# A change to a kernel

A Trainium2 kernel in raw Bass for eight cores. Each change is traced through the code before it is run; then its result is given, and at the end why.

## The inputs

From the reference program:

~~~python
D_MODEL = 1024
BATCH = 8
SEQ = 2048
DEPTH = 1
DEC_BATCH = 128
DEC_SEQ = 8
PAST_LEN = 16384
PAGE_SIZE = 128
D_A = D_MODEL
D_B = D_MODEL
K_A = 3
K_B = 31
PLE_DIM = 256
EPS = 1e-6
LN_EPS = 1e-5
SPLITS = [D_A, 2 * D_A, 3 * D_A, 4 * D_A,
          4 * D_A + D_B, 4 * D_A + 2 * D_B, 4 * D_A + 3 * D_B,
          4 * D_A + 3 * D_B + D_MODEL]
D_IN = 4 * D_A + 3 * D_B + 2 * D_MODEL
kernel_name = "hybrid_shortconv_conformer_conv_decoder_step"
def setup_inputs(seed: int = 0) -> dict:
    key = jax.random.key(seed)
    ks = jax.random.split(key, 24)
    f32 = jnp.float32
    def nrm(k, shape, scale):
        return jax.random.normal(k, shape, f32) * scale
    return {
        "x_prompt": nrm(ks[0], (BATCH, SEQ, D_MODEL), 1.0),
        "x_sample": nrm(ks[1], (DEC_BATCH, DEC_SEQ, D_MODEL), 1.0),
        "state_conv_a": nrm(ks[2], (DEPTH, DEC_BATCH, K_A - 1, D_A), 1.0),
        "state_conv_b": nrm(ks[3], (DEPTH, DEC_BATCH, K_B - 1, D_B), 0.5),
        "p_prompt": nrm(ks[4], (DEPTH, BATCH, SEQ, PLE_DIM), 1.0),
        "p_sample": nrm(ks[5], (DEPTH, DEC_BATCH, DEC_SEQ, PLE_DIM), 1.0),
        "g_mix": 1.0 + nrm(ks[6], (DEPTH, D_MODEL), 0.02),
        "w_in": nrm(ks[7], (DEPTH, D_MODEL, D_IN), D_MODEL ** -0.5),
        "w_conv_a": nrm(ks[8], (DEPTH, K_A, D_A), K_A ** -0.5),
        "w_out_a": nrm(ks[9], (DEPTH, D_A, D_MODEL), D_A ** -0.5),
        "w_conv_b": nrm(ks[10], (DEPTH, K_B, D_B), K_B ** -0.5),
        "b_conv_b": nrm(ks[11], (DEPTH, D_B), 0.02),
        "ln_g": 1.0 + nrm(ks[12], (DEPTH, D_B), 0.02),
        "ln_b": nrm(ks[13], (DEPTH, D_B), 0.02),
        "w_out_b": nrm(ks[14], (DEPTH, D_B, D_MODEL), D_B ** -0.5),
        "w_o": nrm(ks[15], (DEPTH, D_MODEL, D_MODEL), D_MODEL ** -0.5),
        "w_pe": nrm(ks[16], (DEPTH, PLE_DIM, D_MODEL), PLE_DIM ** -0.5),
        "g_ple": 1.0 + nrm(ks[17], (DEPTH, D_MODEL), 0.02),
        "w_pg": nrm(ks[18], (DEPTH, D_MODEL, D_MODEL), D_MODEL ** -0.5),
        "g_final": 1.0 + nrm(ks[19], (D_MODEL,), 0.02),
    }
~~~

## The kernel

This version passes the check below. Parts that the changes do not touch are left out, as marked.

~~~python
import contextlib
import numpy as np
import concourse.bass as bass
import concourse.mybir as mybir
from concourse.bass_utils import run_bass_kernel_spmd
F32 = mybir.dt.float32
BF16 = mybir.dt.bfloat16
AF = mybir.ActivationFunctionType
ALU = mybir.AluOpType
D = 1024
NCH = 8
EPS = 1e-6
LN_EPS = 1e-5
NTOK = 2176
NTB = 1152
V_GMIX, V_GPLE, V_BCONV, V_BCONVS, V_LNG, V_LNB = 0, 8, 16, 24, 32, 40
V_WCA = 48
V_MA, V_MB = 72, 73
NV = 74
# ... lines 20 to 23 left out
NP = 512
# ... lines 25 to 37 left out
class Sched:
# ... lines 39 to 45 left out
    def add(self, eng, fn, reads=(), writes=(), dma=None):
        idx = len(self.ops)
        chan = eng if dma is None else ("dma", dma)
        writes = list(writes)
# ... lines 50 to 77 left out
        self.ops.append(dict(eng=eng, chan=chan, fn=fn, deps=keep, dma=dma, seq=seq,
                             signal=dma is not None))
# ... lines 80 to 82 left out
    def emit(self, final_wait_eng="sp"):
# ... lines 84 to 94 left out
        with contextlib.ExitStack() as st:
# ... lines 96 to 106 left out
            def run(engname, e):
                waited = {}
                for o in ops:
# ... lines 110 to 123 left out
                    if o["signal"]:
                        ins.then_inc(sems[o["chan"]], 16 if o["dma"] is not None else 1)
# ... lines 126 to 130 left out
            def _(e):
                run("pe", e)
            @block.scalar
            def _(e):
                run("act", e)
            @block.vector
            def _(e):
                run("dve", e)
            @block.gpsimd
            def _(e):
                run("pool", e)
            @block.sync
            def _(e):
# ... lines 144 to 147 left out
    def add(self, eng, fn, reads=(), writes=(), dma=None):
        return 0
def build_program():
# ... lines 151 to 176 left out
    lnd = [nc.dram_tensor(f"lnd{i}", [2, 2 * NP * b["wb"] // b["pb"]], F32).ap() for i, b in enumerate(BLOCKS)]
    wpgd = nc.dram_tensor("wpgd", [NCH, 128, D], BF16).ap()
    vsd = nc.dram_tensor("vsd", [NCH, 2, 128, WS], BF16).ap()
    with contextlib.ExitStack() as st:
        def sb(name, shape, dt):
            return st.enter_context(nc.sbuf_tensor("t_" + name, shape, dt))
        idb = sb("idb", [128, 128], BF16)
        onesf = sb("onesf", [128, 128], F32)
        vecs = sb("vecs", [128, NV], F32)
# ... lines 186 to 188 left out
        hista = sb("hista", [128, NCH, 32], F32)
        halo_s = sb("halo_s", [128, NCH, 2], F32)
        uT = sb("uT", [128, NCH, NTB], BF16)
# ... lines 192 to 194 left out
        NRING = 14
# ... lines 196 to 202 left out
        wpg_t = regb[:, 2 * D + 2 * NTB:(NCH + 2) * D + 2 * NTB].rearrange("p (k m) -> p k m", m=D)
# ... lines 204 to 210 left out
        gmix = vta.bitcast(F32)[:, 0:D]
        vt = [t[:, :, HV:WP] for t in vtf]
        vts = [vta[:, 4 * WP + 2 * WS * i:4 * WP + 2 * WS * (i + 1)].rearrange("p (s w) -> p s w", s=2)
               for i in range(2)]
        wdif = [[vta[:, 1536 * i + 512 * q:1536 * i + 512 * q + 512] for q in range(3)] for i in range(2)]
        sexts = sb("sexts", [128, 2, 80], F32)[:]
        NXS = 4
        xsa = sb("xs", [128, NXS * D], F32)
        xs = [xsa[:, D * i:D * i + D] for i in range(NXS)]
        SEXT0 = 6 * D
        mis = sb("mis", [128, SEXT0 + 4 * (1 + NP)], BF16)
        xn, xb = [[mis[:, 2 * D * q + D * i:2 * D * q + D * i + D] for i in range(2)] for q in range(2)]
        u2Ts = [mis[:, 4 * D + D * i:4 * D + D * i + D].rearrange("p (k t) -> p k t", t=128) for i in range(2)]
# ... lines 224 to 230 stand in the diff
        msq = sb("msq", [128, 64], F32)
        rsd = sb("rsd", [128, 64], F32)
        TW = 6 * D
        tmp = sb("tmp", [128, TW], F32)
        junk = tmp.bitcast(BF16)[:, 2 * TW - D:2 * TW]
        accs = sb("accs", [128, NTB], F32)
        accq = sb("accq", [128, NTB], F32)
        tas = [reg[:, NTB * i:NTB * (i + 1)] for i in range(NTA)] + [accs, accq]
        tan = [f"ta{i}" for i in range(NTA)] + ["accs", "accq"]
        vkeeps = [sb(f"vkeep{i}", [128, 2, 64], F32)[:] for i in range(3)]
        skeep = sb("skeep", [128, NCH, 34], F32)
        ps = st.enter_context(nc.psum_tensor("ps", [128, 8, 512], F32))
        psb = ps.bitcast(BF16)
        spans = {}
        def span(nm, region, a, b):
            spans.setdefault(nm, []).append((region, a, b))
        for i in range(NTA):
            span(f"ta{i}", "reg", 4 * NTB * i, 4 * NTB * (i + 1))
        for i in range(2):
            for q in range(8):
                span(f"R{i}_{q}", f"reg", 2 * RP * i, 2 * RP * (i + 1))
                span(f"Rs{i}_{q}", f"reg", 4 * RP + 2 * RS * i, 4 * RP + 2 * RS * (i + 1))
        for k in range(NCH):
            span(f"wpg{k}", "reg", 4 * D + 4 * NTB + 2 * D * k, 4 * D + 4 * NTB + 2 * D * (k + 1))
# ... lines 255 to 259 left out
        for k in range(NCH):
# ... lines 261 to 264 left out
            for u in range(2):
                span(f"ya{k}_{u}", f"y{k}", 0, 1)
            span(f"m{k}", f"y{k}", 0, 1)
            if k == 0:
                span("fz", "y0", 0, 1)
        for b in BLOCKS:
            w = 2 * b["wb"]
            for i in range(TW // w):
                span(f"tmp{w}_{i}", "tmp", w * i, w * i + w)
        for i, nm in enumerate(("A0", "A1", "B0", "B1")):
            for k in (2 * i, 2 * i + 1):
                span(nm, f"c{k}", 0, 2048)
        for i in range(2):
            span(f"xn{i}", "mis", 2 * D * i, 2 * D * i + 2 * D)
            span(f"xb{i}", "mis", 4 * D + 2 * D * i, 4 * D + 2 * D * i + 2 * D)
            span(f"u2T{i}", "mis", 8 * D + 2 * D * i, 8 * D + 2 * D * i + 2 * D)
            for h in range(2):
                span(f"xbh{i}{h}", "mis", 4 * D + 2 * D * i + D * h, 4 * D + 2 * D * i + D * h + D)
                span(f"u2h{i}{h}", "mis", 8 * D + 2 * D * i + D * h, 8 * D + 2 * D * i + D * h + D)
        for nm in ("sexth", "sext_0", "sext_1"):
            span(nm, "mis", 2 * SEXT0, 2 * SEXT0 + 8 * (1 + NP))
        for i, b in enumerate(BLOCKS):
            h = NP * b["wb"] // b["pb"]
            for q in range(3):
# ... lines 289 to 295 stand in the diff
            hw = NP * b["wb"] // b["pb"]
            for i in range((NXS * D - XT0) // hw):
                span(f"xt{hw}_{i}", "xsr", 4 * (XT0 + hw * i), 4 * (XT0 + hw * (i + 1)))
            if f"tmp{hw}_0" not in spans:
                for i in range(TW // hw):
                    span(f"tmp{hw}_{i}", "tmp", hw * i, hw * i + hw)
        span("junk", "tmp", TW - D // 2, TW)
        for i in range(2):
            for nm in (f"vt{i}_0", f"vt{i}_1", f"vt{i}z"):
                span(nm, "vt", 0, 8 * WP)
            for nm in (f"vts{i}h", f"vts{i}_0", f"vts{i}_1"):
                span(nm, "vt", 8 * WP + 4 * WS * i, 8 * WP + 4 * WS * (i + 1))
            for q in range(3):
                span(f"wd{i}{q}", "vt", 3072 * i + 1024 * q, 3072 * i + 1024 * q + 1024)
        span("gmix", "vt", 0, 4 * D)
        def meet(a, b):
            return any(r == q and a0 < b1 and b0 < a1 for r, a0, a1 in spans[a] for q, b0, b1 in spans[b])
        def kind(a):
            return a.split("_")[0] if a[:3] == "tmp" else a[:3].rstrip("0123456789_")
        for i in range(2):
            for h in range(2):
                span(f"Ah{i}{h}", f"c{2 * i + h}", 0, 2048)
                span(f"Bh{i}{h}", f"c{4 + 2 * i + h}", 0, 2048)
        alias = {a: [b for b in spans if kind(a) != kind(b) and meet(a, b)] for a in spans}
        def go(S, plan):
# ... lines 321 to 323 left out
            def palloc():
                p = pairs[pair_ctr[0] % len(pairs)]
                pair_ctr[0] += 1
                return 2 * p
            def pres(b):
                return [f"ps{b}", f"ps{b + 1}"]
            tmp_st = dict(k=0, w=0)
            def talloc():
                w = tmp_st["w"]
                k = tmp_st["k"] % (TW // w)
                tmp_st["k"] += 1
                return tmp[:, w * k:w * k + w], f"tmp{w}_{k}"
            BORDER = [7, 0, 1, 2, 3, 4, 5, 6]
            WL = plan or []
# ... lines 338 to 343 left out
            def pump(maxn=4):
                n = 0
                while n < maxn and wst["nl"] < len(WL) and wst["nl"] - NRING < wst["nd"]:
# ... lines 347 to 350 left out
                    src = wsrc(WL[t])
                    S.add("pool", lambda e, k=k, src=src: e.dma_start(out=ring[k][:, :], in_=src),
                          writes=[f"ring{k}"], dma=f"ring{k}")
            def wuse(nm, j, c0=0):
                t = len(used)
                used.append((nm, c0, j))
                if plan:
                    assert WL[t] == (nm, c0, j)
                    if t >= wst["nl"]:
                        pump(NRING)
                    assert t < wst["nl"] and t - NRING < wst["nd"]
                return t
# ... lines 363 to 377 left out
            def rms_stats(src_ap, src_res, half=False, sink=None):
                sap, sres = sink or (junk, "junk")
# ... lines 380 to 395 left out
            def sample_hist(j):
                S.add("pool", lambda e: e.dma_start(
                    out=vts[j % 2][:, :, 0:240], in_=sb_d[128 * j:128 * j + 128, :, :]),
                    writes=[f"vts{j % 2}h"], dma=f"vts{j % 2}")
# ... lines 400 to 458 left out
            def fill(nf):
# ... lines 460 to 462 left out
            def last_weights(nm, ks):
                t, src = {"wo": (wo_t, w_o), "wpe": (wpe_t, w_pe)}[nm]
# ... lines 465 to 520 left out
            def do_block(bi, blk):
                wb, pb = blk["wb"], blk["pb"]
                sw = wb - pb
                nb = NP // pb
                U = nb
# ... lines 526 to 531 left out
                nt = len(tiles)
# ... lines 533 to 541 left out
                def u_res(k, c0):
                    return [f"uT{t}" for t in range(c0 // 128, (c0 + wb + 127) // 128)]
                def pp(b):
                    return ps[:, b:b + 2, 0:wb]
                def rng(t, u):
                    return t[:, uw * u:uw * u + uw]
                def two(t):
                    return t[:, 0:uw].rearrange("p (s n) -> p s n", s=2)
                def proj(k_, u, src=None, res=None):
                    b = palloc()
                    mm8(b, k_, uT if src is None else src, u_res if res is None else res, u)
                    return b
                def pcols(a):
                    return a[:, :, 0:pb]
                def scols(a):
                    return a[:, :, pb:wb]
                def pph(a, u):
                    return a if U == 1 else a[:, u, :].rearrange("p (s n) -> p s n", s=2)
                def use_pairs(*p):
                    pairs[:] = p
                    pair_ctr[0] = 0
                pend_taps, pend_sums, pend_fin = [], [], []
                def flush(work):
                    while work:
                        work.pop(0)()
                def s2_proj(j):
                    kv, kg = wcol(4, j), wcol(5, j)
                    for u in range(U):
                        s2_unit(j, u, kv, kg)
                        if u == U - 1:
                            wdone(2)
                        if pend_taps:
                            pend_taps.pop(0)()
                    s2_out(j)
                def s2_unit(j, u, kv, kg):
# ... lines 577 to 587 stand in the diff
                        reads=pres(bv) + [tgr], writes=[f"vt{v}_{u}"])
                    if sw:
                        S.add("dve", lambda e, bv=bv, tg=tg, u=u: e.scalar_tensor_tensor(
                            out=vts[v][:, u, 240:304].rearrange("p (s n) -> p s n", s=2), in0=scols(two(tg)), scalar=1.0,
                            in1=scols(pp(bv)), op0=ALU.add, op1=ALU.mult),
                            reads=pres(bv) + [tgr], writes=[f"vts{v}_{u}"])
                        S.add("dve", lambda e, bv=bv, tg=tg, u=u: e.scalar_tensor_tensor(
                            out=vkeep[:, u, :].rearrange("p (s n) -> p s n", s=2), in0=scols(two(tg)), scalar=1.0,
                            in1=scols(pp(bv)), op0=ALU.add, op1=ALU.mult),
                            reads=pres(bv) + [tgr], writes=[f"{vn}{u}"])
                    if last:
                        S.add("dve", lambda e, bv=bv, tg=tg: e.scalar_tensor_tensor(
                            out=vkeep[:, :, 0:15], in0=two(tg)[:, :, NP - 15:NP], scalar=1.0,
                            in1=pp(bv)[:, :, NP - 15:NP], op0=ALU.add, op1=ALU.mult),
                            reads=pres(bv) + [tgr], writes=[f"{vn}{u}"])
                def s2_out(j):
                    v, vkeep, vn = j % 2, vkeeps[j % 3], f"vkeep{j % 3}_"
                    vres = [f"vt{v}_{u}" for u in range(U)]
                    kres = [f"{vn}{u}" for u in range(U)]
                    h0 = HV if bi else 0
                    S.add("sp", lambda e: e.dma_start(out=vd[bi][j, :, :, h0:].rearrange("s p w -> p s w"),
# ... lines 609 to 641 left out
                def s2_conv(j):
                    for _ in s2_conv_g(j):
                        pass
# ... lines 645 to 717 left out
                def ln_stats():
# ... lines 719 to 727 left out
                    tm, tv, ts = lt[0][:, 0:w], lt[0][:, w:2 * w], lt[0][:, 2 * w:4 * w]
                    tmr, tvr, tsr = lt[1][0] + "m", lt[1][0], lt[1][1]
# ... lines 730 to 754 left out
                def s3_chunk(j):
                    flush(pend_taps)
                    S.add("pool", lambda e: e.tensor_copy(out=sext[:, :, 0:1], in_=halo_s[:, j, :].unsqueeze(2)),
                          reads=[f"halo_s{j}"], writes=["sexth"])
                    if sw:
                        S.add("pool", lambda e: e.tensor_copy(
                            out=sexts[:, :, 0:16], in_=hista[:, j, :].rearrange("p (s w) -> p s w", s=2)),
                            reads=["hista"], writes=["sextsh"])
                    kh, kc = wcol(2, j), wcol(1, j)
                    for u in range(U):
                        s3_s(u, proj(kh, u), proj(kc, u))
                        if pend_sums:
                            pend_sums.pop(0)()
                    wdone(2)
                    if U == 1 and pend_sums:
                        pend_sums.pop(0)()
                    ts = [s3_taps(j, u) for u in range(U)] if j == NCH - 1 else None
                    kz, kb = wcol(3, j), wcol(0, j)
                    zs = [s3_z(u, proj(kz, u), proj(kb, u)) for u in range(U)]
                    wdone(2)
                    for u in range(U):
                        if ts is None:
                            pend_taps.append(lambda u=u: s3_gate(j, u, s3_taps(j, u), zs[u]))
                        else:
                            s3_gate(j, u, ts[u], zs[u])
# ... lines 780 to 789 stand in the diff
                    t, r = t0 or talloc()
                    t2 = two(t)
                    parts = [("", "h", pcols, sext[:, :, 0:NP], sext[:, :, 1:1 + NP])]
                    if sw:
                        parts.append(("s", "sh", scols, sexts[:, :, 0:64], sexts[:, :, 16:80]))
                    for (q, qh, cols, prev, cur) in parts:
                        rres = [f"sext{q}_{i}" for i in range(U)] + [f"sext{qh}", "vecs"]
                        o, rq = cols(t2), r + q
                        if t0 is None:
                            S.add("dve", lambda e, o=o, prev=prev: e.tensor_scalar(
                                out=o, in0=pph(prev, u), scalar1=wt[0], scalar2=None, op0=ALU.mult),
                                reads=rres, writes=[rq])
                        for p in ((0, 1) if U == 1 else (u,)):
                            src = prev[:, 1, :] if p == 0 else cur[:, 0, :]
                            if U == 1:
                                oo = o[:, p, :]
                            else:
                                oo, src = o, src.rearrange("p (s n) -> p s n", s=2)
                            S.add("dve", lambda e, oo=oo, src=src: e.scalar_tensor_tensor(
                                out=oo, in0=src, scalar=wt[1], in1=oo, op0=ALU.mult, op1=ALU.add),
                                reads=rres + [rq], writes=[rq])
                        S.add("dve", lambda e, o=o, cur=cur: e.scalar_tensor_tensor(
                            out=o, in0=pph(cur, u), scalar=wt[2], in1=o, op0=ALU.mult, op1=ALU.add),
                            reads=rres + [rq], writes=[rq])
                    return t2, r
                def s3_gate(j, u, t, z):
                    t2, r = t
                    S.add("dve", lambda e: e.tensor_tensor(
                        out=yaT[:, j, uw * u:uw * u + uw].rearrange("p (s n) -> p s n", s=2), in0=t2,
                        in1=two(z[0]), op=ALU.mult),
                        reads=[r, r + "s", z[1]], writes=[f"ya{j}_{u}", r, r + "s"])
                def s3_keep(j):
                    sres = [f"sext_{u}" for u in range(U)]
# ... lines 823 to 832 left out
                def s3_s(u, bh, bc):
                    th, thr = talloc()
                    S.add("act", lambda e: e.activation(out=two(th), in_=pp(bh), func=AF.Copy),
                          reads=pres(bh), writes=[thr])
                    S.add("dve", lambda e: e.tensor_tensor(out=pph(sext[:, :, 1:1 + NP], u), in0=pcols(pp(bc)),
                                                           in1=pcols(two(th)), op=ALU.mult),
                          reads=pres(bc) + [thr], writes=[f"sext_{u}"])
                    if sw:
                        S.add("dve", lambda e: e.tensor_tensor(out=pph(sexts[:, :, 16:80], u), in0=scols(pp(bc)),
                                                               in1=scols(two(th)), op=ALU.mult),
                              reads=pres(bc) + [thr], writes=[f"sexts_{u}"])
                def s3_z(u, bz, bb):
                    tz, tzr = talloc()
                    S.add("act", lambda e: e.activation(out=two(tz), in_=pp(bz), func=AF.Silu),
                          reads=pres(bz), writes=[tzr])
                    S.add("dve", lambda e: e.tensor_tensor(out=two(tz), in0=pp(bb), in1=two(tz), op=ALU.mult),
                          reads=pres(bb) + [tzr], writes=[tzr])
                    return tz, tzr
                hf = n
                own = [(tmp[:, hf * i:hf * i + 2 * hf], [f"tmp{hf}_{i}", f"tmp{hf}_{i + 1}"], 0)
                       for i in range(0, TW // hf - 1, 2)]
                ext = [(xsa[:, XT0 + hf * i:XT0 + hf * i + 2 * hf], [f"xt{hf}_{i}", f"xt{hf}_{i + 1}"], 1)
                       for i in range(0, (NXS * D - XT0) // hf - 1, 2)]
                pool = ext + own
                pst = dict(ext=True)
                def tget(stay=None):
                    ok = [i for i, t in enumerate(pool) if not (stay and t[2])]
                    return pool.pop(([i for i in ok if pool[i][2] == (stay is False)] or ok)[0])
                def tput(t):
                    if pst["ext"] or not t[2]:
                        pool.append(t)
                def tu(t, u):
                    return t[0][:, uw * u:uw * u + uw], t[1][u:u + 1] if U == 2 else t[1]
                def th(t, h, s):
# ... lines 867 to 880 stand in the diff
                    ca, cb = c0 if type(c0) is tuple else (c0, c0)
                    ta, tb = wuse("in", ja, ca), wuse("in", jb, cb)
                    ka, kb = ta % NRING, tb % NRING
                    i = gbuf[0] % 2
                    gbuf[0] += 1
                    d = (wdifx if ca != cb else wdif)[i]
                    ra, rb, rd = f"ring{ka}", f"ring{kb}", [f"w{'x' if ca != cb else 'd'}{i}{q}" for q in range(3)]
                    A, B = ring[ka], ring[kb]
                    for o, a, b, rs, w in ((d[0], B[:, 0:512], A[:, 0:512], [ra, rb], rd[0]),
                                           (d[1], B[:, 512:D], d[0], [rb, rd[0]], rd[1]),
                                           (B[:, 0:512], B[:, 512:D], B[:, 0:512], [rb], rb),
                                           (d[2], A[:, 512:D], d[1], [ra, rd[1]], rd[2])):
                        S.add("dve", lambda e, o=o, a=a, b=b: e.tensor_tensor(out=o, in0=a, in1=b, op=ALU.subtract),
                              reads=rs, writes=[w])
                    gw[c0, ja] = (ta, tb, ka, kb, d, rd)
                def ures(lo, hi):
                    return [f"uT{t}" for t in range(lo // 128, (hi + 127) // 128)]
                def g_pair(c0, ja, jb, evac, fill, mid):
                    ga, gb = tget(c0 == 8 or ja == 7), tget(c0 == 8 or jb == 7)
                    g_core((c0, ja), lambda s: th(gb, 1, s),
                           lambda w, h, s, src, sres: evac(*th((ga, gb)[w], h, s), src, sres), fill, mid)
                    return ga, gb
                def g_core(key, last_, evac, fill, mid, order=(1, 0)):
                    ta, tb, ka, kb, d, rd = gw.pop(key)
                    A, B, ra, rb = ring[ka], ring[kb], [f"ring{ka}"], [f"ring{kb}"]
                    X, C, Y = 0, 1, 2
                    def pt(b):
                        return ps[:, b, 0:wb]
                    def sub(s):
                        r1 = ures(wb * s, wb * s + wb)
                        r2 = ures(hf + wb * s, hf + wb * s + wb)
                        def prod(b, w, wr, src, sr, first):
                            for k in range(4):
                                S.add("pe", lambda e, k=k: e.matmul(
                                    pt(b), lhsT=w[:, 128 * k:128 * k + 128], rhs=src(k), start=first and k == 0,
                                    stop=k == 3, skip_group_check=True), reads=wr + sr, writes=[f"ps{b}"])
                        def ut(k0, c0_):
                            return lambda k: uT[:, k0 + k, c0_:c0_ + wb]
                        def su(q):
                            return lambda k: us[q][:, k, wb * s:wb * s + wb]
                        def copy(out, b, w):
                            S.add("act", lambda e: e.activation(out=out, in_=pt(b), func=AF.Copy),
                                  reads=[f"ps{b}"], writes=w)
                        v22, r22 = last_(s)
                        def plus(out, w):
                            S.add("dve", lambda e: e.tensor_tensor(out=out, in0=pt(X), in1=v22, op=ALU.add),
# ... lines 927 to 945 stand in the diff
                        for w in order:
                            evac(w, 1, s, *((v22, []) if w else (pt(C), [f"ps{C}"])))
                        fill()
                    for s in range(U):
                        sub(s)
# ... lines 951 to 1000 stand in the diff
                          reads=sres + ores, writes=ores)
                def halves(t_, src, res, u, b):
                    k_ = t_ % NRING
                    for si in range(2):
                        c0 = uw * u + wb * si
                        for q in range(2):
                            for k in range(4 * q, 4 * q + 4):
                                S.add("pe", lambda e, k=k, si=si, c0=c0: e.matmul(
                                    ps[:, b + si, 0:wb], lhsT=ring[k_][:, 128 * k:128 * k + 128],
                                    rhs=src[:, k, c0:c0 + wb], start=(k == 0), stop=(k == NCH - 1)),
                                    reads=[f"ring{k_}"] + res(k, c0), writes=[f"ps{b + si}"])
                            if (si, q) != (1, 1):
                                yield
                held = {}
                zs = [(j, u) for j in range(NCH) for u in range(U)]
                def cres(j, u):
                    return [f"c{j}_{u}"] if U == 2 else [f"c{j}_0", f"c{j}_1"]
# ... lines 1018 to 1025 left out
                def z_silu(i):
                    if i < len(zs):
                        j, u = zs[i]
                        c, r = rng(cbuf[:, j], u), cres(j, u)
                        S.add("act", lambda e: e.activation(out=c, in_=c, func=AF.Silu,
                                                            scale=vcol(V_LNG, j), bias=vcol(V_LNB, j)),
                              reads=r + ["vecs"], writes=r)
                def z_part(j, u):
# ... lines 1034 to 1036 left out
                    t_ = held["z", j]
# ... lines 1038 to 1060 left out
                tg, tah = {}, {}
                def gate_plain(j):
                    t_ = wuse("in", j, 7)
# ... lines 1064 to 1072 left out
                def gate_gen(j):
                    t_ = wuse("in", j, 7)
                    g = tget(False)
                    b = palloc()
                    yield from halves(t_, uT, u_res, 0, b)
                    o, r = tu(g, 0)
                    S.add("act", lambda e: e.activation(out=two(o), in_=pp(b), func=AF.Tanh, scale=0.5),
                          reads=pres(b), writes=r)
                    wfree(t_)
                    tg["a", j] = g
                def o_part(br, j, u):
                    src, sres = (yaT, "ya") if br == "a" else (cbufb, "yb")
# ... lines 1085 to 1089 left out
                    t_, g = held[br, j], tg[br, j]
# ... lines 1091 to 1150 left out
                def gates(br, c0, ja, jb, *parts, mids=()):
# ... lines 1152 to 1156 left out
                    def mid(end):
                        for _ in range(len(todo) if end else 1):
                            if todo:
                                todo.pop(0)()
# ... lines 1161 to 1201 left out
                def s6_B(ti):
                    sl = ti % 2
                    b = palloc()
                    for h in range(2):
# ... lines 1206 to 1210 left out
                        src = psb[:, b + h, 0:512].rearrange("p (k t) -> p k t", t=128)
# ... lines 1212 to 1217 left out
                def s6_C(ti, split=False):
                    sl = ti % 2
                    be, bg = palloc(), palloc()
                    if ti < nt - 1:
                        be, bg = bg, be
# ... lines 1223 to 1238 left out
                    if split:
                        for h in range(2):
                            S.add("act", lambda e, h=h: e.activation(out=B2[:, h], in_=ps[:, bg + h, :], func=AF.Tanh,
                                                                     scale=rs2_ap),
# ... lines 1243 to 1273 left out
                def s6_last(ti):
# ... lines 1275 to 1279 left out
                    for h in range(2):
                        rb = f"Bh{sl}{h}"
# ... lines 1282 to 1313 left out
                if bi == 0:
# ... lines 1315 to 1364 left out
                    s2_ev(1, 0, 4, 6)
# ... lines 1366 to 1369 left out
                    pump(NRING)
                    sample_hist(0)
                    sample_hist(1)
                    mm(3, 0)
                    wdone(2)
                    s2_ev(0, 1, 0, 2)
                    s2_out(0)
                    mm(3, 1)
                    wdone(2)
                    s2_ev(1, 1, 4, 6)
                    s2_out(1)
                    pair_ctr[0] = 0
                else:
                    use_pairs(3, 0, 1, 2)
                    s2_proj(0)
                    us_make(0)
                    us_make(1)
                    s2_proj(1)
# ... lines 1388 to 1409 stand in the diff
                else:
                    flush(pend_sums)
                    s2_conv(6)
                    c = pair_ctr[0]
                    lru = [pairs[(c + i) % 4] for i in range(4)]
                use_pairs(*lru)
                if not bi:
                    gate_plain(0)
                flush(pend_sums)
                gate_plain(1)
                if not bi:
                    us_make(2)
                g_weights(7, 2, 3)
                use_pairs(*(lru[0:2] if U == 2 else lru[2:3]))
                s2_conv(7)
                pgk = []
                def pg():
                    for _ in range(2):
                        if pgk:
                            pg_mul(pgk.pop(0))
                if not bi:
                    pg_tile(pool.pop([i for i, t in enumerate(pool) if not t[2]][-1]))
# ... lines 1432 to 1543 left out
        S = Sched(nc)
# ... lines 1545 to 1548 left out
def kernel(x_prompt, x_sample, state_conv_a, state_conv_b, p_prompt, p_sample,
# ... lines 1550 to 1556 left out
    vecs = np.zeros((128, NV), np.float32)
# ... lines 1558 to 1593 left out
    cols = np.arange(9 * D)
# ... lines 1595 to 1635 left out
~~~

## The check

Each version is built for the chip and then run in the instruction-level simulator with its race detector on. The run must end, and the outputs must be finite and agree with the reference within bounds. A version can fail by a data race, a semaphore race, a deadlock, NaN or inf, wrong values, a read of memory that it has not written, or a refusal by the build. The simulator fills memory that was never written with NaN and refuses most reads of bytes that still belong to an earlier tile. The race detector takes semaphore waits and drains, with what follows from them, as order. Queue order serves between TensorE's matmuls and transposes, except in the row-tile case below; on another engine it does not order a compute instruction's write after an earlier compute instruction's read, whatever the distance. It also counts as data races, when nothing orders them, two engines on one PSUM bank and 32-partition quadrant, reads included; two matmuls from different row tiles of one tiling mode into one bank and quadrant; and two Pool instructions in which different Q7 cores both read or both write the same 16 partitions, the cores being counted from each operand's start partition. A wait on an engine's compute instruction covers its earlier compute instructions. Most reads of SBUF or PSUM bytes last written under another tensor's name are refused, padding included.

## Change 1, to the kernel above

~~~diff
--- before.py
+++ after.py
@@ -224,7 +224,7 @@
         sext = mis.bitcast(F32)[:, SEXT0 // 2:SEXT0 // 2 + 2 * (1 + NP)].rearrange("p (s w) -> p s w", s=2)
         HMAX = NTB // 2
         XT0 = 2 * HMAX
-        wdifx = [[xsa.bitcast(BF16)[:, 4 * HMAX + 1536 * i + 512 * q:4 * HMAX + 1536 * i + 512 * q + 512]
+        wdifx = [[xsa.bitcast(BF16)[:, 8 * HMAX + 1536 * i + 512 * q:8 * HMAX + 1536 * i + 512 * q + 512]
                   for q in range(3)] for i in range(2)]
         pgo = [t[:, 12 * HMAX:12 * HMAX + D] for t in (xsa.bitcast(BF16), mis)]
         ssq = sb("ssq", [128, 64], F32)
@@ -289,7 +289,8 @@
                 span(f"us{i}{q}", "mis", 8 * h * q, 8 * h * (q + 1))
             span(f"us{i}3", "xsr", 0, 8 * h)
             for q in range(3):
-                span(f"wx{i}{q}", "xsr", 8 * HMAX + 3072 * i + 1024 * q, 8 * HMAX + 3072 * i + 1024 * (q + 1))
+                span(f"wx{i}{q}", "xsr", 16 * HMAX + 3072 * i + 1024 * q, 16 * HMAX + 3072 * i + 1024 * (q + 1))
+        span("ux2", "xsr", 8 * HMAX, 16 * HMAX)
         for i in range(NXS):
             span(f"xs{i}", "xsr", 4 * D * i, 4 * D * (i + 1))
         for b in BLOCKS:
@@ -577,11 +578,12 @@
                     bv = proj(kv, u)
                     bg = proj(kg, u)
                     s2_ev(j, u, bv, bg)
-                def s2_ev(j, u, bv, bg):
+                def s2_ev(j, u, bv, bg, t=None):
                     v, vkeep, vn = j % 2, vkeeps[j % 3], f"vkeep{j % 3}_"
-                    tg, tgr = talloc()
-                    S.add("act", lambda e, bg=bg, tg=tg: e.activation(out=two(tg), in_=pp(bg), func=AF.Tanh, scale=0.5),
-                          reads=pres(bg), writes=[tgr])
+                    tg, tgr = t or talloc()
+                    if t is None:
+                        S.add("act", lambda e, bg=bg, tg=tg: e.activation(out=two(tg), in_=pp(bg), func=AF.Tanh, scale=0.5),
+                              reads=pres(bg), writes=[tgr])
                     S.add("dve", lambda e, bv=bv, tg=tg, u=u: e.scalar_tensor_tensor(
                         out=pph(vt[v], u), in0=pcols(two(tg)), scalar=1.0, in1=pcols(pp(bv)),
                         op0=ALU.add, op1=ALU.mult),
@@ -780,10 +782,11 @@
                     pend_taps.append(lambda: s3_keep(j))
                 def s3_tap0(j, u):
                     t, r = talloc()
-                    S.add("act", lambda e: e.activation(
-                        out=two(t), in_=pph(sext[:, :, 0:NP], u), func=AF.Copy,
-                        scale=vecs[:, V_WCA + 3 * j:V_WCA + 3 * j + 1]),
-                        reads=[f"sext_{i}" for i in range(U)] + ["sexth", "vecs"], writes=[r])
+                    for q, cols, prev in [("", pcols, sext[:, :, 0:NP])] + ([("s", scols, sexts[:, :, 0:64])] if sw else []):
+                        S.add("act", lambda e, cols=cols, prev=prev: e.activation(
+                            out=cols(two(t)), in_=pph(prev, u), func=AF.Copy,
+                            scale=vecs[:, V_WCA + 3 * j:V_WCA + 3 * j + 1]),
+                            reads=[f"sext{q}_{i}" for i in range(U)] + [f"sext{q}h", "vecs"], writes=[r + q])
                     return t, r
                 def s3_taps(j, u, t0=None):
                     wt = [vecs[:, V_WCA + 3 * j + k:V_WCA + 3 * j + k + 1] for k in range(3)]
@@ -867,14 +870,20 @@
                     return t[0][:, hf * h + wb * s:hf * h + wb * s + wb], t[1][h:h + 1]
                 us = [(mis if q < 3 else xsa.bitcast(BF16))[:, 4 * hf * (q % 3):4 * hf * (q % 3 + 1)].rearrange(
                     "p (k t) -> p k t", k=4) for q in range(4)]
+                usr = [f"us{bi}{q}" for q in range(4)]
+                us2 = us[2]
+                def us_far():
+                    us[2], usr[2] = xsa.bitcast(BF16)[:, 4 * HMAX:8 * HMAX].rearrange("p (k t) -> p k t", k=4), "ux2"
+                def us_near():
+                    us[2], usr[2] = us2, f"us{bi}2"
                 def us_make(q):
                     a11, a12 = uT[:, 0:4, 0:hf], uT[:, 4:8, 0:hf]
                     a21, a22 = uT[:, 0:4, hf:N], uT[:, 4:8, hf:N]
                     o, a, b, op = [(us[0], a21, a22, ALU.add), (us[1], us[0], a11, ALU.subtract),
                                    (us[2], a12, us[1], ALU.subtract), (us[3], a11, a21, ALU.subtract)][q]
                     S.add("dve", lambda e: e.tensor_tensor(out=o, in0=a, in1=b, op=op),
-                          reads=[f"uT{t}" for t in range(nt)] + ([f"us{bi}{q - 1}"] if q in (1, 2) else []),
-                          writes=[f"us{bi}{q}"])
+                          reads=[f"uT{t}" for t in range(nt)] + ([usr[q - 1]] if q in (1, 2) else []),
+                          writes=[usr[q]])
                 gw = {}
                 gbuf = [0]
                 def g_weights(c0, ja, jb):
@@ -927,19 +936,19 @@
                                   reads=[f"ps{X}", "gx"] + r22, writes=w)
                         prod(X, A[:, 0:512], ra, ut(0, wb * s), r1, True)
                         copy(pt(C), X, [f"ps{C}"])
-                        prod(Y, d[0], [rd[0]], su(0), [f"us{bi}0"], True)
+                        prod(Y, d[0], [rd[0]], su(0), [usr[0]], True)
                         copy(v22, Y, r22)
                         fill()
-                        prod(X, d[1], [rd[1]], su(1), [f"us{bi}1"], False)
+                        prod(X, d[1], [rd[1]], su(1), [usr[1]], False)
                         plus(pt(Y), [f"ps{Y}"])
                         prod(C, A[:, 512:D], ra, ut(4, wb * s), r1, False)
                         evac(0, 0, s, pt(C), [f"ps{C}"])
                         fill()
-                        prod(X, B[:, 0:512], rb, su(3), [f"us{bi}3"], False)
+                        prod(X, B[:, 0:512], rb, su(3), [usr[3]], False)
                         copy(pt(C), X, [f"ps{C}", "gx"])
                         plus(v22, r22)
                         mid(s == U - 1)
-                        prod(Y, B[:, 512:D], rb, su(2), [f"us{bi}2"], False)
+                        prod(Y, B[:, 512:D], rb, su(2), [usr[2]], False)
                         evac(1, 0, s, pt(Y), [f"ps{Y}"])
                         fill()
                         prod(C, d[2], [rd[2]], ut(4, hf + wb * s), r2, False)
@@ -951,50 +960,75 @@
                     wfree(ta)
                     wfree(tb)
                 held2 = {}
-                def value(j):
-                    t_ = wuse("in", j, 4)
-                    held2[j] = palloc()
-                    yield from halves(t_, uT, u_res, 0, held2[j])
+                def gate2(j):
+                    t_ = wuse("in", j, 5)
+                    for u in range(U):
+                        b = palloc()
+                        yield from halves(t_, uT, u_res, u, b)
+                        t, r = talloc()
+                        S.add("act", lambda e, b=b, t=t: e.activation(out=two(t), in_=pp(b), func=AF.Tanh, scale=0.5),
+                              reads=pres(b), writes=[r])
+                        held2[j, u] = t, r
+                        yield
                     wfree(t_)
                 def s2_late(j):
-                    t_ = wuse("in", j, 5)
-                    bg = proj(t_ % NRING, 0)
+                    use_pairs(*((2, 3) if j == NCH - 1 else (0, 1)) if U == 2 else (0, ))
+                    t_ = wuse("in", j, 4)
+                    for u in range(U):
+                        s2_ev(j, u, proj(t_ % NRING, u), None, held2[j, u])
                     wfree(t_)
-                    s2_ev(j, 0, held2[j], bg)
                     s2_out(j)
                 def s3_pair(j, filler):
                     flush(pend_taps)
-                    flush(pend_sums)
+                    if U == 1:
+                        flush(pend_sums)
                     g_weights((3, 0), j, j)
                     S.add("pool", lambda e: e.tensor_copy(out=sext[:, :, 0:1], in_=halo_s[:, j, :].unsqueeze(2)),
                           reads=[f"halo_s{j}"], writes=["sexth"])
-                    use_pairs(1 if j > 1 else 0, 3)
+                    if sw:
+                        S.add("pool", lambda e: e.tensor_copy(
+                            out=sexts[:, :, 0:16], in_=hista[:, j, :].rearrange("p (s w) -> p s w", s=2)),
+                            reads=["hista"], writes=["sextsh"])
+                    use_pairs(*((2, 0, 1, 3) if U == 2 else (1 if j > 1 else 0, 3)))
                     th_, tc_ = wuse("in", j, 2), wuse("in", j, 1)
-                    s3_s(0, proj(th_ % NRING, 0), proj(tc_ % NRING, 0))
+                    for u in range(U):
+                        s3_s(u, proj(th_ % NRING, u), proj(tc_ % NRING, u))
+                        if pend_sums:
+                            pend_sums.pop(0)()
                     wfree(th_)
                     wfree(tc_)
-                    (tz, tzr), (tv, tvr) = talloc(), talloc()
-                    use_pairs(2)
+                    tzs = [talloc() for u in range(U)]
+                    tv, tvr = talloc()
+                    use_pairs(*((2, 3) if U == 2 else (2, )))
                     taps = []
+                    nf = [0]
                     def fill():
-                        if not taps:
-                            taps.append(s3_tap0(j, 0))
+                        if nf[0] % 4 == 0:
+                            taps.append(s3_tap0(j, nf[0] // 4))
+                        nf[0] += 1
                         next(filler, None)
+                    def piece(h, s):
+                        if U == 2:
+                            return tzs[h][0][:, wb * s:wb * s + wb], tzs[h][1]
+                        return tzs[0][0][:, n * h:n * h + n], tzs[0][1]
                     def evac(w, h, s, src, sres):
-                        a = tz[:, n * h:n * h + n]
+                        a, r = piece(h, s)
                         if w == 0:
-                            S.add("act", lambda e: e.activation(out=a, in_=src, func=AF.Silu), reads=sres, writes=[tzr])
+                            S.add("act", lambda e: e.activation(out=a, in_=src, func=AF.Silu), reads=sres, writes=[r])
                         else:
                             S.add("dve", lambda e: e.tensor_tensor(out=a, in0=src, in1=a, op=ALU.mult),
-                                  reads=(sres or [tvr]) + [tzr], writes=[tzr])
-                    def mid(end):
-                        taps[0] = s3_taps(j, 0, taps[0])
-                    g_core(((3, 0), j), lambda s: (tv[:, 0:n], [tvr]), evac, fill, mid, (0, 1))
+                                  reads=(sres or [tvr]) + [r], writes=[r])
+                            if h == 0:
+                                u = len(taps) - 1
+                                taps[u] = s3_taps(j, u, taps[u])
+                    g_core(((3, 0), j), lambda s: (tv[:, wb * s:wb * s + wb] if U == 2 else tv[:, 0:n], [tvr]),
+                           evac, fill, lambda end: None, (0, 1))
                     for _ in filler:
                         pass
-                    s3_gate(j, 0, taps[0], (tz, tzr))
+                    for u in range(U):
+                        s3_gate(j, u, taps[u], tzs[u])
                     s3_keep(j)
-                    use_pairs(3)
+                    use_pairs(*((0, 1) if j == NCH - 2 else (2, 3)) if U == 2 else (3, ))
                     s2_conv(j - 1)
                 def ev_gate(o, ores, src, sres):
                     S.add("act", lambda e: e.activation(out=o, in_=src, func=AF.Tanh, scale=0.5),
@@ -1388,22 +1422,30 @@
                     us_make(2)
                     us_make(3)
                 s3_chunk(0)
-                if sw:
+                if bi:
+                    s3_pair(1, gate2(2))
+                else:
                     sample_hist(2)
-                s3_pair(1, value(2)) if bi else s3_chunk(1)
-                for j in range(2, NCH):
-                    if bi:
-                        use_pairs(0)
-                        s2_late(j)
-                        s3_pair(j, value(j + 1) if j < NCH - 1 else gate_gen(0))
-                        continue
-                    s2_conv(j - 2)
-                    s2_proj(j)
-                    s3_chunk(j)
+                    us_far()
+                    us_make(0)
+                    us_make(1)
+                    s3_chunk(1)
+                    us_make(2)
+                    us_make(3)
+                    s2_conv(0)
+                    s2_proj(2)
+                    s3_pair(2, gate2(3))
+                    sample_hist(3)
+                for j in range(2 if bi else 3, NCH if bi else NCH - 1):
+                    s2_late(j)
+                    s3_pair(j, gate2(j + 1) if j < NCH - 1 else gate_gen(0))
                     if sw and j + 1 < NCH:
                         sample_hist(j + 1)
-                    if j < 5:
-                        us_make((0, 1, 3)[j - 2])
+                if not bi:
+                    s2_late(7)
+                    use_pairs(0, 1, 2, 3)
+                    s3_chunk(7)
+                    us_near()
                 flush(pend_taps)
                 if bi:
                     lru = [0, 2, 1, 3]
~~~

### Trace

1. The hunks in diff order.
- `wdifx` moves in `xsa` from bf16 element 2304 to 4608. The `wx` spans follow, and a new span `ux2` covers bytes 4608 to 9216 of `xsr`.
- `s2_ev` takes an optional ready tanh tile `t`.
- `s3_tap0` gains a sample part, written as `r + "s"`.
- `usr`, `us_far` and `us_near` are added; they swap entry 2 of the list `us`. `us_make` uses `usr`.
- `g_core` takes its resource names from `usr`.
- `value` becomes `gate2`, which holds a tanh in a `tmp` slot. `s2_late` projects the value column.
- `s3_pair` handles U == 2: pairs, fills, taps and gates.
- The block loop is rewritten: block 0 runs `s3_pair` for j = 2..6 between `us_far()` and `us_near()`.

2. Sizes. NTB = 1152, so HMAX = 576. The spans and shapes give block 0 wb = 288, pb = 256, U = 2, hf = 576, and block 1 wb = 512, U = 1, hf = 512. `xsa` has 8192 bf16 elements; `wdifx` now ends at 4608 + 3072 = 7680, inside it. Its span starts at byte 16*576 = 9216 = 2*4608, which agrees. The far `us[2]` is elements 2304 to 4608, bytes 4608 to 9216, which agrees with `ux2`. `kind("ux2")` is `ux`, so it aliases `xs*` and `xt*`. `pgo[0]` at 6912 to 7936 now meets `wdifx[1]` at 6144 to 7680. Its span is left out, and it is printed as used only after `s2_conv(7)`, past the pairs. No fault is shown here.

3. Why is the far buffer needed? Near `us[2]` in block 0 is `mis` elements 8*576 = 4608 to 6912. `sext` starts at element SEXT0 = 6144. The two overlap while `s3_pair` uses `sext`, so `us_far` is necessary. In block 1 near `us[2]` ends at 12*512 = 6144 and is clear.

4. `tmp` slots in block 0: 6144/576 = 10. In a pair starting at slot k without sums: th k, k+1; tz k+2, k+3; tv k+4; tap 0 k+5; gate k+6 (fourth `next`); tap 1 k+7; gate k+8 (eighth `next`). Nothing wraps onto a live tile. Any slots taken by `s2_conv` are in left-out lines; the gate tile at k+6 is overwritten only by the eighth allocation after k+8. No fault is shown.

5. Fill counts. `g_core` calls `fill` four times per `sub`. `nf` is 0 in sub 0 and 4 in sub 1 when a tap is appended, each before `evac(1, 0, s)`. There `len(taps) - 1` is 0 and then 1. For U = 1 it is 0 once. Closed by `if nf[0] % 4 == 0`.

6. `piece(h, s)` for U = 2 is `tzs[h]` columns 288*s to 288*s + 288. Token half h starts at 576h = uw*u, so h is the unit. `tv[:, wb * s:wb * s + wb]` stays within 576. Correct.

7. PSUM in block 0. The h and c projections use pairs 2, 0, 1, 3. Then `use_pairs(2, 3)` puts the two gate groups on banks 4, 5 and 6, 7, while `g_core` uses banks 0, 1, 2. Does bank 1 have its written bits set before `prod(C, ..., False)` adds to the ACT copy? `proj(tc_, 0)` on pair 0 has just written banks 0 and 1 there. The Trainium skill's PSUM page says that ACT writes leave the bits alone and a matmul without the first flag adds where they are set. Closed.

8. `s3_tap0`, sample part: `sexts[:, u, 0:64]` viewed as [2, 32] against `scols(two(t))` [2, 32], equal. The first activation writes `r` and takes the waits on the slot; the second follows it on ACT. `s3_taps` reads `rq = r + "s"`, which orders DVE after it. Closed.

9. History and conv order in block 0. `sample_hist(2)`, conv 0, `s2_proj(2)`, pair 2 (conv 1), `sample_hist(3)`, `s2_late(3)`, and so on to pair 6 (conv 5), `sample_hist(7)`, `s2_late(7)`, chunk 7; then conv 6 and 7 follow in the old code. Every chunk is met once, and `held2[7, u]` comes from `gate2(7)` in pair 6. Correct.

10. When is the swapped `us[2]` looked up? `us_make` evaluates `o` in its list when called, so after `us_far()` the instruction of `us_make(2)` writes the far buffer in `xsa`. The reader is `return lambda k: us[q][:, k, wb * s:wb * s + wb]`, used as `S.add("pe", lambda e, k=k: e.matmul(... rhs=src(k) ...))`. `src(k)` stands inside the outer lambda. `Sched.add` does not call it: it stores `fn=fn` in `self.ops`. The engine `e` exists only in `run`, in `emit`, which loops over `ops` after the program has been collected.

11. State of `us` at that time: it is one list per `do_block` call, and block 0 ends its pairs with `us_near()`, which restores `us[2] = us2`. So every `su(2)` matmul of block 0's pairs 2 to 6 is emitted with the near `mis` address. Its dependency, `[usr[2]]`, was evaluated at `add` and names `ux2`. Data are written at `xsa` bytes 4608 to 9216 and read at `mis` bytes 9216 to 13824. Does a default argument freeze `us[2]`? None does: only `k` is bound.

12. What does the first such matmul read? Pair 2, s = 0, k = 0 takes `mis` bytes 9216 to 9792, inside `u2T0` (8192 to 10240). No printed line writes these before pair 2: `us[1]` ends at 9216 and `us_make(2)` went to `xsa`. Left-out lines might write `u2T` earlier. Even then k = 3, s = 0 covers elements 6336 to 6624, inside `sext`, which holds fp32 products. Read as bf16, every low half is an arbitrary 16-bit pattern, and about one in 256 has the all-ones exponent. Over 144 such halves on 128 partitions, NaN or inf is practically certain.

13. Is a race met first? PE waits for DVE's `plus(pt(Y))`, queued after both `s3_s` writes of `sext`. For the halo word at byte 12288 (k = 2, s = 1), the DVE taps of unit 0 waited on `sexth` before the s = 1 `plus`. Next chunk's `s3_s` waits on later PE projections, and the next Pool halo write waits on the unit 1 taps, queued after the multiply that reads Y. The stray read is thus ordered by other waits. The bytes carry the tensor name `mis`, so no ownership refusal is evident.

14. Effect: Y of `prod(Y, B[:, 512:D], ..., su(2), ...)` goes through `evac(1, 0, ...)` into `tz`, then `yaT` in `s3_gate`, and on towards the output. Block 1 never swaps `us` and is unaffected.

15. Ranking. The late lookup of `us[2]` is certain on every schedule. Unwritten bytes come in as NaN, and fp32 halves read as bf16 give NaN or inf too. Finite wrong values or a refusal of an unwritten read are the less likely forms. The forecast is a failure by NaN or inf.

Verdict before the run: it produces NaN or inf (chance of passing: 4 in 100).

### Result

The version read memory that it had not written, or went out of bounds.

~~~text
RuntimeError: Attempt to read data for sbuf tensor t_mis (id: 35) accessed memory that's uninitialized
~~~

## Trying a fix

Steps 10 to 12 of the trace found this fault; the message shows the unwritten-read form. `t_mis` is the near `us[2]` buffer, which block 0's `su(2)` matmuls read at emit although `us_make(2)` filled `xsa`. The repair must fix the tile when `su` is called, beside `usr[2]`.

~~~diff
--- before.py
+++ after.py
@@ -927,5 +927,6 @@
                             return lambda k: uT[:, k0 + k, c0_:c0_ + wb]
                         def su(q):
-                            return lambda k: us[q][:, k, wb * s:wb * s + wb]
+                            uq = us[q]
+                            return lambda k: uq[:, k, wb * s:wb * s + wb]
                         def copy(out, b, w):
                             S.add("act", lambda e: e.activation(out=out, in_=pt(b), func=AF.Copy),
~~~

`su(2)` now takes the tile while the program is collected, so block 0's pairs 2 to 6 read the `xsa` bytes that `ux2` tracks, and later products read the near tile. The patch adds no instruction and no space. What remains open is a second fault hidden so far: the left-out users of `pgo` against the moved `wdifx`, or the order of PSUM and `tmp` uses in the U == 2 pairs. A pass is likelier than not. Chance of passing: 83 in 100.

The patched version passed the check.

The pass confirms that taking the tile when `su(2)` is called lets block 0 read what `us_make(2)` wrote; the patched version was not run on a chip. The patch cures the fault, adds no wait or instruction, and gives up no part of the change. It does not show how the left-out `pgo` lines meet the moved `wdifx`, only that the check found no fault there. The forecast's two remaining worries did not show.

## Why change 1 failed

The rule comes from the code: a name read inside a stored lambda is looked up when `emit` calls it, while `reads=` is evaluated at `add`. Address and dependency disagree if the name is rebound to another tile for good between `add` and `emit`. Before the change `us` was filled once per block and never rebound, so the late lookup found the same tile. A chip would multiply stale bytes and `sext` halves in place of the operand, so its output would be harmed too; not run.

The trace in hindsight. The cause was reached, but the forecast named the wrong form of failure. Steps 10 and 11 decided it, and both hold.

Step 15 is right about the late lookup but wrong about its form: it expects unwritten bytes to come in as NaN and ranks "a refusal of an unwritten read" among "the less likely forms". The simulator refused the read before any output could show NaN. Step 12 had already placed the first such read in bytes with no printed writer.

The failing run settles step 12's doubt whether left-out lines fill all the bytes read: they do not. Step 4 rested partly on left-out conv lines, and step 2 on the unseen span of `pgo`; the patched version passed with both as they were, so no second fault was hidden there for this check.

To carry over. When a change rebinds a list entry between two buffers in a builder that stores closures and emits them later, check for each closure whether it takes the entry at `add` or at emission, and whether a rebinding falls between the taking of its address and that of its dependency name. If the late address points at bytes with no writer before that read, expect the checker to refuse most such reads before NaN can reach an output.
